# A change to a kernel

A Trainium2 kernel in Tile. Each change is traced through the code before it is run; then its result is given, and at the end why.

## The inputs

From the reference program:

~~~python
D_MODEL = 1024
BATCH = 1
SEQ = 1024
DEPTH = 2
MIX_WIDTH = D_MODEL
A_WIDTH = MIX_WIDTH // 2
B_WIDTH = MIX_WIDTH - A_WIDTH
A_HEADS = 4
A_V_HEAD = A_WIDTH // A_HEADS
A_QK_HEAD = A_V_HEAD // 2
B_HEAD = 64
B_Q_HEADS = B_WIDTH // B_HEAD
B_KV_HEADS = 2
B_REP = B_Q_HEADS // B_KV_HEADS
GRID_W = 64
ROPE_THETA = 10000.0
NUM_BUCKETS = 32
MAX_DISTANCE = 128
Q_BLOCK = 128
EPS = 1e-6
SPLIT_SIZES = [A_WIDTH, A_WIDTH, A_WIDTH, A_WIDTH,
               B_WIDTH, B_KV_HEADS * B_HEAD, B_KV_HEADS * B_HEAD, B_WIDTH]
IN_COLS = sum(SPLIT_SIZES)
SPLIT_POINTS = [int(v) for v in np.cumsum(SPLIT_SIZES)[:-1]]
D_MIX = D_MODEL
A_WIDTH_2 = D_MIX // 2
A_GROUPS = 8
A_GDIM = A_WIDTH_2 // A_GROUPS
CHUNK = 128
B_HEADS = 8
HEAD_DIM = (D_MIX - A_WIDTH_2) // B_HEADS
B_WIDTH_2 = B_HEADS * HEAD_DIM
IDX_HEADS = 8
IDX_DIM = HEAD_DIM
TOPK_MAX = 256
LN_EPS = 1e-5
ALPHA = (2.0 * DEPTH) ** 0.25
BETA = (8.0 * DEPTH) ** -0.25
D_IN = sum(SPLITS)
_drawn_inputs = setup_inputs
def setup_inputs(seed=0):
    out = dict(first_inputs(seed))
    for name, value in second_inputs(seed + 1).items():
        if name != "x":
            out[name + "_2"] = value
    return out
def setup_inputs(seed=0):
    import zlib
    import numpy as np
    out = dict(_drawn_inputs(seed))
    spreads = {}
    factors = {'q_norm_g': 8.0,
     'k_norm_g': 8.0,
     'v_norm_g_2': 31.692,
     'v_norm_b_2': 29.407,
     'b_spatial_2': 8.0}
    for name, (base, spread) in spreads.items():
        noise = np.random.default_rng([zlib.crc32(name.encode()), seed]).standard_normal(out[name].shape)
        drawn = base * np.exp(spread * noise) if base else spread * noise
        out[name] = __import__('jax').numpy.asarray(drawn.astype(out[name].dtype))
    for name, factor in factors.items():
        out[name] = (out[name] * factor).astype(out[name].dtype)
    return out
~~~

## The kernel

This version passes the check below. Parts that the changes do not touch are left out, as marked.

~~~python
import math
from collections import deque
from contextlib import ExitStack
import numpy as np
import concourse.bass as bass
import concourse.tile as tile
from concourse import mybir
from concourse._compat import with_exitstack
F32 = mybir.dt.float32
F32R = mybir.dt.float32r
I32 = mybir.dt.int32
AF = mybir.ActivationFunctionType
ALU = mybir.AluOpType
AX = mybir.AxisListType
PSUM = bass.MemoryType.PSUM
DRAM = bass.MemoryType.DRAM
D = 1024
S = 1024
KT = 8
# ... lines 20 to 27 stand in the diff
NEG = -1.0e30
BIG = 3.0e38
N_COLS = 3328
GW = 1920
GP = 2112
MM = 216
# ... lines 34 to 37 left out
def run_all(gen):
    for _ in gen:
        pass
def merge(primary, primary_cost, filler, filler_cost):
    done_p = done_f = 0.0
    ratio = filler_cost / max(primary_cost, 1.0)
    alive = filler is not None
    for c in primary:
        done_p += c
        while alive and done_f < done_p * ratio:
            try:
                done_f += next(filler)
            except StopIteration:
                alive = False
    if alive:
        run_all(filler)
class Kern:
    def __init__(self, ctx, tc, a, out):
# ... lines 56 to 61 stand in the diff
        self.ps_s = P(name="ps_s", bufs=2, space=PSUM)
        self.ps_b = P(name="ps_b", bufs=4, space=PSUM)
        self.dram = P(name="dram", bufs=1, space=DRAM)
# ... lines 65 to 75 stand in the diff
        return self.ps_s.tile([128, 1024], F32, tag="w", name=name)
    def rstd(self, v, n):
        nc = self.nc
        V = nc.vector
        y = self.st(n, name="rs_y")
        t = self.st(n, name="rs_t")
        vh = self.st(n, name="rs_v")
        V.tensor_scalar(y.bitcast(I32), v.bitcast(I32), -0.5, 1597463007.0, op0=ALU.mult, op1=ALU.add)
        V.tensor_scalar(vh, v, -0.5, None, op0=ALU.mult)
        for _ in range(3):
            V.tensor_tensor(t, y, y, op=ALU.mult)
            V.tensor_tensor(t, t, vh, op=ALU.mult)
            V.scalar_tensor_tensor(y, t, 1.5, y, op0=ALU.add, op1=ALU.mult)
        return y
    def split_pool(self, hi, lo, src):
        self.nc.gpsimd.tensor_scalar(hi, src, 1.0, 1.0, op0=ALU.mult, op1=ALU.mult)
        self.nc.gpsimd.tensor_tensor(lo, src, hi.bitcast(F32), op=ALU.subtract)
    def constants(self):
        nc, a = self.nc, self.a
        self.ident = self.consts.tile([128, 128], F32, name="ident")
# ... lines 96 to 100 left out
    def constants_late(self):
        nc, a = self.nc, self.a
        self.cos_a = self.block.tile([128, NT, 32], F32, name="cos_a")
        self.sin_a = self.block.tile([128, NT, 32], F32, name="sin_a")
# ... lines 105 to 120 left out
        nc.vector.tensor_reduce(sm, pr, axis=AX.X, op=ALU.add)
# ... lines 122 to 124 left out
        self.subg = []
# ... lines 126 to 152 left out
    def weights(self, wsrc, chunks):
        nc = self.nc
        raws, parts = {}, {}
        def load(i):
            c0, n = chunks[i]
            raws[i] = self.slot([128, KT, n], name="w_raw")
            nc.sync.dma_start(raws[i], wsrc[:, c0:c0 + n].rearrange("(k p) c -> p k c", p=128))
        def split(i):
            c0, n = chunks[i]
            hi = self.slot([128, KT, n], F32R, name="w_hi")
            lo = self.slot([128, KT, n], F32R, name="w_lo")
# ... lines 164 to 177 left out
    def project(self, wget, i, n, consume):
        nc = self.nc
        hi, lo = wget(i)
        for half in range(2):
            sl = slice(half * 512, half * 512 + 512)
            ps = self.bank(name="proj")
            for kt in range(KT):
                nc.tensor.matmul(ps[0:n], hi[:, kt, :], self.h_hi[kt][:, sl], start=kt == 0, stop=False)
                nc.tensor.matmul(ps[0:n], hi[:, kt, :], self.h_lo[kt][:, sl], start=False, stop=False)
                nc.tensor.matmul(ps[0:n], lo[:, kt, :], self.h_hi[kt][:, sl], start=False, stop=kt == KT - 1)
                if kt % 2 == 1:
                    if kt == KT - 1:
                        consume(half, ps)
                    yield 6 * MM
                    self.run_post()
    def later(self, steps, fn):
        self.post.append([steps, fn])
# ... lines 195 to 203 left out
    def put_q(self, qs, sl, ps, scale):
        nc = self.nc
        for c, (h, o) in enumerate(((slice(0, 64), slice(64, 128)), (slice(64, 128), slice(0, 64)))):
            nc.scalar.activation(qs[c][h, sl], ps[h], AF.Copy, scale=scale)
            nc.vector.scalar_tensor_tensor(qs[c][o, sl], ps[h], scale, qs[c].bitcast(F32)[h, sl],
                                           op0=ALU.mult, op1=ALU.subtract)
    def put_k(self, kd, kl, sl, ps):
        nc = self.nc
        for c, (h, o) in enumerate(((slice(0, 64), slice(64, 128)), (slice(64, 128), slice(0, 64)))):
            nc.scalar.activation(kd[c][h, sl], ps[h], AF.Copy)
            nc.scalar.activation(kd[c][o, sl], ps[h], AF.Copy)
            if isinstance(kl, list):
                nc.vector.tensor_tensor(kl[c][h, sl], ps[h], kd[c].bitcast(F32)[h, sl], op=ALU.subtract)
                nc.vector.tensor_tensor(kl[c][o, sl], ps[h], kd[c].bitcast(F32)[h, sl], op=ALU.subtract)
            else:
                nc.vector.tensor_tensor(kl[h, sl], ps[h], kd[c].bitcast(F32)[h, sl], op=ALU.subtract)
    def to_tokens(self, src, put):
        nc = self.nc
        for j in range(2):
            b = self.bank(name="tok").rearrange("p (t f) -> p t f", t=4)
            for i in range(4):
                t = 4 * j + i
                nc.tensor.transpose(b[:, i, :], src[:, t * 128:(t + 1) * 128], self.ident)
            put(j, b)
    def keep_raw(self, name):
        nc = self.nc
        raw = self.slot([128, S], name=name)
        def consume(half, ps):
            nc.scalar.copy(raw[:, half * 512:half * 512 + 512], ps)
        return raw, consume
    def gate_chunk(self, gate, scale=None):
        nc = self.nc
        def consume(half, ps):
            sl = slice(half * 512, half * 512 + 512)
            th = self.md([128, 512], name="th", tag="th")
            nc.scalar.activation(th, ps, AF.Tanh, scale=0.5)
            nc.vector.scalar_tensor_tensor(gate[:, sl], th, 1.0, ps, op0=ALU.add, op1=ALU.mult)
            if scale is not None:
                nc.gpsimd.tensor_scalar(gate[:, sl], gate[:, sl], scale, 1.0, op0=ALU.mult, op1=ALU.mult)
        return consume
# ... lines 244 to 247 left out
    def h_first(self, xt, t, g):
        nc = self.nc
        h = self.slot([128, D], name="nr_h")
        ss = self.st(1)
        nc.scalar.activation(h, xt, AF.Square, accum_out=ss)
        v = self.st(1)
        nc.vector.tensor_scalar(v, ss, 1.0 / D, EPS, op0=ALU.mult, op1=ALU.add)
        r = self.rstd(v, 1)
        nc.vector.tensor_scalar(h, xt, r, None, op0=ALU.mult)
        ts = slice(t * 128, t * 128 + 128)
        for j in range(2):
            b = self.bank(name="hT").rearrange("p (k f) -> p k f", k=4)
            for i in range(4):
                kt = 4 * j + i
                nc.tensor.transpose(b[:, i, :], h[:, kt * 128:kt * 128 + 128], self.ident)
            for i in range(4):
                kt = 4 * j + i
                gk = g[:, kt:kt + 1]
                nc.scalar.activation(self.h_hi[kt][:, ts], b[:, i, :], AF.Copy, scale=gk)
                nc.vector.scalar_tensor_tensor(self.h_lo[kt][:, ts], b[:, i, :], gk,
                                               self.h_hi[kt].bitcast(F32)[:, ts], op0=ALU.mult, op1=ALU.subtract)
# ... lines 269 to 330 stand in the diff
        yield from self.project(wget, i0, 128, consume)
        s.kd = [self.slot([128, S], F32R, name="g_kd") for _ in range(2)]
        s.kl = [self.slot([128, S], F32R, name="g_kl") for _ in range(2)]
        self.later(2, lambda: self.rope_rows(l, raw_k, self.kg[l], lambda sl, b: self.put_k(s.kd, s.kl, sl, b)))
        raw_v, consume = self.keep_raw("g_vT")
        yield from self.project(wget, i0 + 1, 128, consume)
        s.v = [self.slot([128, NT, 128], F32R, name="g_v") for _ in range(2)]
        def v_tok(j, b):
            js = slice(4 * j, 4 * j + 4)
            for g in range(2):
                hi, lo = s.v[g][:, js, 0:64], s.v[g][:, js, 64:128]
                nc.scalar.copy(hi, b[:, :, g * 64:g * 64 + 64])
                nc.vector.tensor_tensor(lo, b[:, :, g * 64:g * 64 + 64], hi.bitcast(F32), op=ALU.subtract)
        self.later(2, lambda: self.to_tokens(raw_v, v_tok))
    def proj_gqa(self, l, u, wget, i0):
        raw_q, consume = self.keep_raw("g_qT")
        yield from self.project(wget, i0, 128, consume)
        u.qs = [self.slot([128, S], F32R, name="g_q0"), self.slot([128, S], F32R, name="g_q1")]
        self.later(2, lambda: self.rope_rows(l, raw_q, self.qg[l], lambda sl, b: self.put_q(u.qs, sl, b, 0.125)))
        u.gate = self.slot([128, S], name="g_g")
        yield from self.project(wget, i0 + 1, 128, self.gate_chunk(u.gate))
        self.flush_post()
    def scores(self, ps, q, qrows, kd, kl, qb, n):
        nc = self.nc
        qc = slice(qb * 128, qb * 128 + 128)
        for c0 in range(0, n, 512):
            c = slice(c0, min(c0 + 512, n))
            nc.tensor.matmul(ps[:, c], q[:, qc], kd[:, c], start=True, stop=False)
            nc.tensor.matmul(ps[:, c], q[qrows, qc], kl[qrows, c], start=False, stop=True)
# ... lines 360 to 370 left out
    def attn_gqa(self, l, j, u, s, y_dram):
        nc = self.nc
        g = j // 2
        rows = (slice(0, 64), slice(64, 128))
        items = [(p, h, b) for p in range(4) for h in range(2) for b in range(2)]
        P, PT, Y = {}, {}, {}
        def stage_a(i):
# ... lines 378 to 380 left out
            nm, r = self.st(1), self.st(1)
            nc.vector.tensor_reduce(nm, ps, axis=AX.X, op=ALU.max, negate=True)
            pt = P[i] = self.slot([128, S], name="g_p")
            nc.scalar.activation(pt, ps, AF.Exp, bias=nm, accum_out=r)
            ri = self.st(1)
            nc.vector.reciprocal(ri, r)
            nc.gpsimd.tensor_scalar(pt, pt, ri, 0.5, op0=ALU.mult, op1=ALU.mult)
        def stage_b(i):
# ... lines 389 to 392 left out
            hi, lo = PT[p, h]
            self.flip(P.pop(i), 8, hi, lo, slice(b * 128, b * 128 + 128))
        def stage_c(i):
            p, h, b = items[i]
            hi, lo = PT.pop((p, h))
            po = self.bank(name="g_o")
# ... lines 399 to 407 left out
            nc.vector.tensor_tensor(y[rows[h]], po[0:64, 0:256], t, op=ALU.add)
            if h == 1:
                ps = slice(p * 256, p * 256 + 256)
                nc.gpsimd.tensor_tensor(y, y, u.gate[:, ps], op=ALU.mult)
# ... lines 412 to 414 left out
        for i in range(n + 4):
            if i < n:
                stage_a(i)
                yield 4 * MM
            if 0 <= i - 2 < n:
                stage_b(i - 2)
                yield 8 * 107
            if 0 <= i - 3 < n and items[i - 3][2] == 1:
                stage_c(i - 3)
                yield 16 * 109
# ... lines 425 to 431 stand in the diff
        P, PT, C = {}, {}, {}
# ... lines 433 to 455 stand in the diff
            P[i] = pt[0]
        def stage_b(i):
            p, b = items[i]
            if b == 0:
                PT[p] = ([self.slot([128, 4, 256], F32R, name="d_ph") for _ in range(2)],
                         [self.slot([128, 4, 256], F32R, name="d_pl") for _ in range(2)])
            hi, lo = PT[p]
            self.flip(P.pop(i), 8, hi, lo, slice(b * 128, b * 128 + 128))
        def stage_c(i):
            p, b = items[i]
# ... lines 466 to 475 stand in the diff
            nc.scalar.activation(sq, po, AF.Square)
            C[p] = (o, sq)
        def stage_d(i):
            p, b = items[i]
            o, sq = C[p]
            ps = self.bank(name="d_ss")
            for k in range(2):
                nc.tensor.matmul(ps[:, 2 * k:2 * k + 2], sq[:, 128 * k:128 * k + 128], self.ones2,
                                 start=True, stop=True)
            v = self.st(2)
            nc.vector.tensor_scalar(v, ps[:, 0:4].rearrange("p (k two) -> p k two", two=2)[:, :, 0],
                                    1.0 / 128, EPS, op0=ALU.mult, op1=ALU.add)
            r = self.rstd(v, 2)
            dh = self.md([128, 256], F32R, name="d_dh")
            dl = self.md([128, 256], F32R, name="d_dl")
# ... lines 491 to 508 left out
        for i in range(n + 6):
            if i < n:
                stage_a(i)
                yield 8 * MM
            if 0 <= i - 2 < n:
                stage_b(i - 2)
                yield 8 * 107
            if 0 <= i - 3 < n and items[i - 3][1] == 1:
                stage_c(i - 3)
                yield 24 * 109
            if 0 <= i - 4 < n and items[i - 4][1] == 1:
                stage_d(i - 4)
                yield 400
            if 0 <= i - 5 < n and items[i - 5][1] == 1:
                stage_e(i - 5)
                yield 2 * 109
# ... lines 525 to 547 stand in the diff
        banks = []
        for c in range(2):
            cs = slice(c * 512, c * 512 + 512)
            b = self.bank(name="out")
            for kt in range(KT):
                nc.tensor.matmul(b, hi[:, kt, :], self.wo_hi[kt][:, cs], start=kt == 0, stop=False)
                nc.tensor.matmul(b, hi[:, kt, :], self.wo_lo[kt][:, cs], start=False, stop=False)
                nc.tensor.matmul(b, lo[:, kt, :], self.wo_hi[kt][:, cs], start=False, stop=kt == KT - 1)
            banks.append(b)
        return banks
    def out_first(self, l, y_dram, x_src, x_dst, next_h):
        nc, a = self.nc, self.a
        pg = self.slot([128, D], name="pg")
        nc.sync.dma_start(pg, bcast(a["post_norm_g"][l], D))
        ys = {t: self.load_y(y_dram, t) for t in range(2)}
        pend = None
        for t in range(NT):
# ... lines 565 to 570 left out
            ss = self.st(2)
            for c in range(2):
                nc.scalar.activation(xn[:, c * 512:c * 512 + 512], banks[c], AF.Square, accum_out=ss[:, c:c + 1])
            v = self.st(1)
            nc.vector.tensor_tensor(v, ss[:, 0:1], ss[:, 1:2], op=ALU.add)
            nc.vector.tensor_scalar(v, v, 1.0 / D, EPS, op0=ALU.mult, op1=ALU.add)
            r = self.rstd(v, 1)
            for c in range(2):
                cs = slice(c * 512, c * 512 + 512)
# ... lines 580 to 584 left out
            pend = (t, xn)
        next_h(*pend)
    def first_layer(self, l, y_dram):
        a = self.a
# ... lines 589 to 595 stand in the diff
        wget = self.weights(w, chunks)
        self.post = []
        unit = [Ctx() for _ in range(8)]
        s = Ctx()
        PJ = 48 * MM
        def proj(k):
            if k < 4:
                return self.proj_diff(l, k, unit[k], wget, 4 * k), 4 * PJ
            def both():
                if k == 4:
# ... lines 606 to 611 stand in the diff
            return self.attn_gqa(l, k - 4, unit[k], s, y_dram), 16 * (4 * MM + 856) + 8 * 16 * 109
# ... lines 613 to 622 stand in the diff
        V = nc.vector
        self.cs_dram = [self.dram.tile([128, S], F32, name="cos2_d"), self.dram.tile([128, S], F32, name="sin2_d")]
        pi_ = self.slot([128, S], I32, name="pos_i")
        nc.sync.dma_start(pi_, bass.AP(tensor=a["positions_2"].tensor, offset=a["positions_2"].offset,
                                       ap=[[0, 128], [1, S]]))
        fs = self.block.tile([128, 2], F32, name="freq")
        nc.sync.dma_start(fs, a["freq"])
        ang = self.slot([128, S], name="ang")
        V.tensor_copy(ang, pi_)
        V.tensor_scalar(ang, ang, fs[:, 0:1], None, op0=ALU.mult)
        C1, C2 = 6.28125, 1.935307179586477e-3
        c2a = float(np.float32(np.round(C2 * 2.0 ** 22) / 2.0 ** 22))
        c2b = float(C2 - c2a)
        magic = 12582912.0
        for i, quarter in enumerate((0.25, 0.0)):
            n = self.slot([128, S], name="turns")
            V.tensor_scalar(n, ang, 1.0 / (2.0 * math.pi), quarter, op0=ALU.mult, op1=ALU.add)
            V.tensor_scalar(n, n, magic, None, op0=ALU.add)
            V.tensor_scalar(n, n, -magic, None, op0=ALU.add)
            r = self.slot([128, S], name="angr")
            V.scalar_tensor_tensor(r, n, -C1, ang, op0=ALU.mult, op1=ALU.add)
            V.scalar_tensor_tensor(r, n, -c2a, r, op0=ALU.mult, op1=ALU.add)
            V.scalar_tensor_tensor(r, n, -c2b, r, op0=ALU.mult, op1=ALU.add)
            if quarter:
                V.tensor_scalar(r, r, math.pi / 2, None, op0=ALU.add)
            else:
                V.tensor_scalar(r, r, fs[:, 1:2], None, op0=ALU.mult)
# ... lines 650 to 656 stand in the diff
        nc.sync.dma_start(c, a["c_2"][0].rearrange("(k p) -> p k", p=128))
        th = self.block.tile([128, KT], F32, name="c_th")
# ... lines 659 to 665 stand in the diff
                    w = self.slot([128, D], name="m_w")
                    nc.sync.dma_start(w, a["w_ada_2"][l, kt * 128:kt * 128 + 128, third * D:third * D + D])
                    if kt == 0:
# ... lines 669 to 675 stand in the diff
                row = self.slot([1, D], name="m_b")
# ... lines 677 to 683 stand in the diff
                    nc.tensor.matmul(b, self.ones_r, hi[:, cs], start=True, stop=False)
                    nc.tensor.matmul(b, self.ones_r, lo[:, cs], start=False, stop=True)
                    nc.vector.tensor_tensor(row[:, cs], row[:, cs], b[0:1], op=ALU.add)
                nc.sync.dma_start(self.mod_dram[l][third:third + 1, :], row)
    def constants_second(self):
        nc, a = self.nc, self.a
        self.cmask = self.block.tile([128, 256], F32, name="cmask")
# ... lines 691 to 693 left out
        self.zero_one = self.block.tile([128, 1], F32, name="zero_one")
        nc.vector.memset(self.zero_one, 1.0)
    def ln_stats(self, src, n):
        nc = self.nc
        k = n // 512
        bs = self.st(6 * k, name="bs")
# ... lines 700 to 706 left out
    def h_second(self, xt, t, scale, shift):
# ... lines 708 to 712 left out
        for j in range(2):
            b = self.bank(name="hT").rearrange("p (k f) -> p k f", k=4)
            for i in range(4):
                kt = 4 * j + i
                nc.tensor.transpose(b[:, i, :], h[:, kt * 128:kt * 128 + 128], self.ident)
            for i in range(4):
                kt = 4 * j + i
                x = self.md([128, 128], name="h2T", tag="h2T")
                nc.scalar.activation(x, b[:, i, :], AF.Identity, scale=scale[:, kt:kt + 1], bias=shift[:, kt:kt + 1])
                self.split_pool(self.h_hi[kt][:, ts], self.h_lo[kt][:, ts], x)
    def rope_cols(self, ps, sl, n, out):
        nc = self.nc
        sw = self.md([128, 512], name="sw", tag="th")
        for b in range(0, n, 64):
            nc.scalar.copy(sw[b:b + 32], ps[b + 32:b + 64])
            nc.scalar.copy(sw[b + 32:b + 64], ps[b:b + 32])
        nc.vector.tensor_tensor(out, ps[0:n], self.cos2[0:n, sl], op=ALU.mult)
        nc.gpsimd.tensor_tensor(sw[0:n], sw[0:n], self.sin2[0:n, sl], op=ALU.mult)
        nc.vector.tensor_tensor(out, out, sw[0:n], op=ALU.add)
# ... lines 732 to 738 stand in the diff
    def key_chunk(self, kd, kl, rest):
        nc = self.nc
# ... lines 741 to 757 stand in the diff
            rl = self.slot([128, n], name="i_r")
            nc.scalar.activation(rl, ps[:, 0:n], AF.Relu)
            if h == 0:
                nc.vector.tensor_scalar(sc, rl, wi[:, qb, 0:1], None, op0=ALU.mult)
# ... lines 762 to 769 stand in the diff
        m = len(qbs)
        best = self.block.tile([128, 8], I32, name="tk_best")
# ... lines 772 to 778 stand in the diff
            V.tensor_scalar(cand[:, 0:m], best[:, 0:m], mask, None, op0=ALU.bitwise_xor)
            for i, qb in enumerate(qbs):
                n = 128 * (qb + 1)
                V.tensor_scalar(junk[:, 0:n], scs[qb], cand.bitcast(F32)[:, i:i + 1], None, op0=ALU.is_ge,
                                op1=ALU.add, accum_out=cnt[:, i:i + 1])
                yield n / 0.96 + 130
            V.tensor_scalar(pred[:, 0:m], cnt[:, 0:m], TOPK - 0.5, None, op0=ALU.is_ge)
            V.copy_predicated(best[:, 0:m], pred[:, 0:m], cand[:, 0:m])
            yield 250
        for i, qb in enumerate(qbs):
            n = 128 * (qb + 1)
            sc, thr = scs[qb], best.bitcast(F32)[:, i:i + 1]
            need = self.st(1)
            V.tensor_scalar(junk[:, 0:n], sc, thr, None, op0=ALU.is_gt, op1=ALU.add, accum_out=need)
# ... lines 793 to 803 left out
    def sgu_weights(self, l):
        nc, a = self.nc, self.a
        raw = self.slot([128, 8, 128], name="ws_raw")
        nc.sync.dma_start(raw, a["w_spatial_2"][l].rearrange("g t s -> t g s"))
        nc.gpsimd.affine_select(raw, raw, pattern=[[0, 8], [-1, 128]], base=0, channel_multiplier=1,
# ... lines 809 to 811 left out
        def put(j, b):
            js = slice(4 * j, 4 * j + 4)
            nc.scalar.copy(self.ws_hi[:, js, :], b)
            nc.vector.tensor_tensor(self.ws_lo[:, js, :], b, self.ws_hi.bitcast(F32)[:, js, :], op=ALU.subtract)
        self.to_tokens(raw.rearrange("p g s -> p (g s)"), put)
        self.bs = self.block.tile([128, 8], F32, name="b_s", tag="b_s")
        nc.sync.dma_start(self.bs, a["b_spatial_2"][l].rearrange("g t -> t g"))
    def sgu_rows(self, l, vt, stats):
        nc, a = self.nc, self.a
        mv = self.block.tile([128, NT, 2], F32, name="v_mv", tag="v_mv")
        for t in range(NT):
            nc.vector.bn_aggr(mv[:, t, :], stats[:, t].rearrange("p j s -> p (j s)"))
# ... lines 824 to 831 stand in the diff
        for j in range(4):
            x = vt[j]
            js = slice(j * 128, j * 128 + 128)
            for t in range(NT):
                nc.vector.tensor_scalar(x[:, t, :], x[:, t, :], mv[:, t, 0:1], r[:, t:t + 1],
                                        op0=ALU.subtract, op1=ALU.mult)
            nc.gpsimd.tensor_tensor(x, x, gb[:, None, js].to_broadcast([128, NT, 128]), op=ALU.mult)
            nc.gpsimd.tensor_tensor(x, x, bb[:, None, js].to_broadcast([128, NT, 128]), op=ALU.add)
            hi = self.slot([128, NT, 128], F32R, name="vn_hi")
            lo = self.slot([128, NT, 128], F32R, name="vn_lo")
            self.split_pool(hi, lo, x)
            mx = self.slot([128, NT, 128], name="mixed")
            for i in range(2):
                g = 2 * j + i
                gs = slice(i * 64, i * 64 + 64)
# ... lines 847 to 853 left out
    def proj_sgu(self, l, wget, i0, y_dram):
# ... lines 855 to 858 left out
        for j in range(4):
            raw, consume = self.keep_raw("vT")
# ... lines 861 to 869 left out
        for j in range(4):
            gate = self.slot([128, S], name="za")
# ... lines 872 to 886 left out
    def proj_keys(self, u, wget, i0):
        nc = self.nc
        u.kd = self.slot([128, S], F32R, name="s_kd")
        u.kl = self.slot([128, S], F32R, name="s_kl")
        raw = self.slot([64, S], name="s_vT")
# ... lines 892 to 903 left out
        u.qs = [self.slot([128, S], F32R, name="s_q0"), self.slot([128, S], F32R, name="s_q1")]
        yield from self.project(wget, i0, 128, self.q_chunk(u.qs))
        u.gate = self.slot([128, S], name="s_g")
        yield from self.project(wget, i0 + 1, 128, self.gate_chunk(u.gate))
        self.flush_post()
    def attn_sparse(self, hp, u, s, masks, y_dram):
        nc = self.nc
        rows = (slice(0, 64), slice(64, 128))
        items = [(p, h, b) for p in range(4) for h in range(2) for b in range(2)]
        P, PT, Y = {}, {}, {}
        def stage_a(i):
            p, h, b = items[i]
            qb = 2 * p + b
# ... lines 917 to 919 left out
            nm, r = self.st(1), self.st(1)
# ... lines 921 to 923 left out
            pt = P[i] = self.slot([128, n], name="s_p")
            nc.scalar.activation(pt, ps[:, 0:n], AF.Exp, bias=nm, scale=-1.0, accum_out=r)
            ri = self.st(1)
            nc.vector.reciprocal(ri, r)
            nc.gpsimd.tensor_scalar(pt, pt, ri, 0.5, op0=ALU.mult, op1=ALU.mult)
        def stage_b(i):
# ... lines 930 to 934 left out
            hi, lo = PT[p, h]
            self.flip(P.pop(i), 2 * p + b + 1, hi, lo, slice(b * 128, b * 128 + 128))
        def stage_c(i):
            p, h, b = items[i]
            hi, lo = PT.pop((p, h))
            po = self.bank(name="s_o")
# ... lines 941 to 968 left out
    def second_layer(self, l, y_dram):
        nc, a = self.nc, self.a
        chunks = [(3200, 72)] + [(2688 + 128 * j, 128) for j in range(4)]
# ... lines 972 to 977 left out
        wget = self.weights(a["w_in_2"][l], chunks)
# ... lines 979 to 982 left out
        ki = self.slot([128, S], F32R, name="i_kd")
        kil = self.slot([128, S], F32R, name="i_kl")
        wr = self.slot([8, S], name="i_wT")
        wi = self.block.tile([128, NT, 8], F32, name="i_w", tag="i_w")
        def rest(sl, ps):
            nc.scalar.copy(wr[:, sl], ps[64:72])
        run_all(self.project(wget, 0, 72, self.key_chunk(ki, kil, rest)))
        def w_tok():
            b = self.bank(name="i_wt")
            for t in range(NT):
                nc.tensor.transpose(b[:, 8 * t:8 * t + 8], wr[:, t * 128:t * 128 + 128], self.ident[0:8, 0:8])
            nc.vector.tensor_scalar(wi.rearrange("p t h -> p (t h)"), b[:, 0:64], 8.0 ** -0.5, None, op0=ALU.mult)
        self.later(2, w_tok)
        qi = []
        for j in range(4):
# ... lines 998 to 1017 stand in the diff
        nc.sync.dma_start(gate, bcast(self.mod_dram[l][2], D))
        nc.sync.dma_start(lg, bcast(a["ln_g_2"][l], D))
        nc.sync.dma_start(lb, bcast(a["ln_b_2"][l], D))
        ys = {t: self.load_y(y_dram, t) for t in range(2)}
        pend = None
        for t in range(NT):
            xt = self.slot([128, D], name="xres2")
            nc.sync.dma_start(xt, x_src[t * 128:t * 128 + 128, :])
            banks = self.out_tile(ys.pop(t))
            if t + 2 < NT:
                ys[t + 2] = self.load_y(y_dram, t + 2)
            xn = self.slot([128, D], name="xn2")
            for c in range(2):
                cs = slice(c * 512, c * 512 + 512)
                nc.vector.tensor_tensor(xn[:, cs], banks[c], gate[:, cs], op=ALU.mult)
# ... lines 1033 to 1043 left out
def tile_two_blocks(ctx, tc, a, out, dbg=None):
# ... lines 1045 to 1048 left out
    with tc.tile_pool(name="block1", bufs=1) as k.block:
        g = k.col_gain(a["pre_norm_g"][0], "pre_g0")
        k.new_h()
        for t in range(NT):
            xt = k.slot([128, D], name="x_in")
# ... lines 1054 to 1064 stand in the diff
                g = k.col_gain(a["pre_norm_g"][l + 1], f"pre_g{l + 1}")
                nh = lambda t, xn, g=g: k.h_first(xn, t, g)
            else:
                sh, sc = k.col_gain(k.mod_dram[0][0], "shift0"), k.col_gain(k.mod_dram[0][1], "scale0")
                nh = lambda t, xn, sc=sc, sh=sh: k.h_second(xn, t, sc, sh)
            k.out_first(l, y_dram, x, x_new, nh)
            x = x_new
    with tc.tile_pool(name="block2", bufs=1) as k.block:
        k.constants_second()
        for l in range(DEPTH):
            y_dram = k.dram.tile([D, S], F32, name=f"y2_{l}")
            k.second_layer(l, y_dram)
            if l + 1 < DEPTH:
                x_new = k.dram.tile([S, D], F32, name=f"x2_{l}")
                k.new_h()
                sh, sc = k.col_gain(k.mod_dram[1][0], "shift1"), k.col_gain(k.mod_dram[1][1], "scale1")
# ... lines 1081 to 1086 left out
def shape_constants():
    c = {"ident": np.eye(128, dtype=np.float32)}
    rows = np.repeat(np.arange(16, dtype=np.float32), 64)
# ... lines 1090 to 1120 left out
~~~

## The check

Each version is built for the chip and then run in the instruction-level simulator with its race detector on. The run must end, and the outputs must be finite and agree with the reference within bounds. A version can fail by a data race, a semaphore race, a deadlock, NaN or inf, wrong values, a read of memory that it has not written, or a refusal by the build. The simulator fills memory that was never written with NaN and refuses most reads of bytes that still belong to an earlier tile. Tile gives a tile its slot at its first write; tiles of one tag take their slots in the order in which the code first writes them, while other ready work may be reordered; a deadlock over slots is found when the kernel is built.

## Change 1, to the kernel above

~~~diff
--- before.py
+++ after.py
@@ -20,8 +20,9 @@
 NT = 8
 DEPTH = 2
 EPS = 1e-6
-N_SLOTS = 43
-MID_BUFS = {"md": 8, "y": 3, "th": 3, "h2T": 4, "ro": 2, "vg": 1, "vb": 1}
+N_SLOTS = 39
+N_PAIRS = 3
+MID_BUFS = {"md": 7, "y": 3, "th": 4, "h2T": 2}
 LN_EPS = 1e-5
 ALPHA = (2.0 * DEPTH) ** 0.25
 TOPK = 256
@@ -56,6 +57,7 @@
         self.tc, self.nc, self.a, self.out = tc, tc.nc, a, out
         P = lambda **k: ctx.enter_context(tc.tile_pool(**k))
         self.slots = P(name="slots", bufs=N_SLOTS)
+        self.pairs = P(name="pairs", bufs=N_PAIRS)
         self.consts = P(name="consts", bufs=1)
         self.small = P(name="small", bufs=24)
         self.mid = P(name="mid", bufs=4)
@@ -65,11 +67,12 @@
         self.block = None
     def slot(self, shape, dt=F32, name="slot"):
         return self.slots.tile(shape, dt, tag="s", name=name)
+    def pair(self, shape, dt=F32, name="pair"):
+        return self.pairs.tile(shape, dt, tag="p", name=name)
     def st(self, n, dt=F32, name="st"):
         return self.small.tile([128, n], dt, tag="st", name=name, padded_shape=[128, 16])
     def md(self, shape, dt=F32, name="md", tag="md"):
-        pool = self.mid if tag in ("md", "y", "th", "h2T") else self.block
-        return pool.tile(shape, dt, tag=tag, name=name, bufs=MID_BUFS[tag])
+        return self.mid.tile(shape, dt, tag=tag, name=name, bufs=MID_BUFS[tag])
     def bank(self, shape=(128, 512), name="bank"):
         return self.ps_b.tile(list(shape), F32, tag="b", name=name)
     def wide(self, name="wide"):
@@ -269,62 +272,73 @@
     def new_h(self):
         self.h_hi = [self.slot([128, S], F32R, name="h_hi") for _ in range(KT)]
         self.h_lo = [self.slot([128, S], F32R, name="h_lo") for _ in range(KT)]
+    def with_side(self, gen, cost, side, n):
+        done = taken = 0
+        for c in gen:
+            yield c
+            done += c
+            while taken < n * done / cost:
+                taken += 1
+                next(side, None)
     def proj_diff(self, l, hd, u, wget, i0):
         nc = self.nc
-        u.qs = [self.slot([128, S], F32R, name="d_q0"), self.slot([128, S], F32R, name="d_q1")]
-        yield from self.project(wget, i0, 128, lambda half, ps: self.put_q(
-            u.qs, slice(half * 512, half * 512 + 512), ps, 0.125))
+        raw, consume = self.keep_raw("d_vT")
+        yield from self.project(wget, i0, 128, consume)
+        u.v = self.pair([128, NT, 256], F32R, name="d_v")
+        def v_tok(j, b):
+            v = u.v[:, 4 * j:4 * j + 4, :]
+            nc.scalar.copy(v[:, :, 0:128], b)
+            nc.vector.tensor_tensor(v[:, :, 128:256], b, v.bitcast(F32)[:, :, 0:128], op=ALU.subtract)
+        self.later(2, lambda: self.to_tokens(raw, v_tok))
+        u.gate = self.slot([128, S], name="d_g")
+        yield from self.project(wget, i0 + 1, 128, self.gate_chunk(u.gate, self.subg[l]))
         u.kd = [self.slot([128, S], F32R, name="d_k0"), self.slot([128, S], F32R, name="d_k1")]
         u.kl = self.slot([128, S], F32R, name="d_kl")
-        yield from self.project(wget, i0 + 1, 128, lambda half, ps: self.put_k(
+        yield from self.project(wget, i0 + 2, 128, lambda half, ps: self.put_k(
             u.kd, u.kl, slice(half * 512, half * 512 + 512), ps))
-        raw, consume = self.keep_raw("d_vT")
-        yield from self.project(wget, i0 + 2, 128, consume)
-        u.v = [self.slot([128, 4, 256], F32R, name="d_v0"), self.slot([128, 4, 256], F32R, name="d_v1")]
-        def v_tok(j, b):
-            nc.scalar.copy(u.v[j][:, :, 0:128], b)
-            nc.vector.tensor_tensor(u.v[j][:, :, 128:256], b, u.v[j].bitcast(F32)[:, :, 0:128], op=ALU.subtract)
-        self.later(2, lambda: self.to_tokens(raw, v_tok))
-        u.gate = self.slot([128, S], name="d_g")
-        yield from self.project(wget, i0 + 3, 128, self.gate_chunk(u.gate, self.subg[l]))
+        u.qs = [self.slot([128, S], F32R, name="d_q0"), self.slot([128, S], F32R, name="d_q1")]
+        yield from self.project(wget, i0 + 3, 128, lambda half, ps: self.put_q(
+            u.qs, slice(half * 512, half * 512 + 512), ps, 0.125))
         self.flush_post()
     def rope_rows(self, l, raw, g, done):
         nc = self.nc
         qt = self.slot([128, NT, 128], name="r_q")
         sq = self.slot([128, NT, 128], name="r_sq")
+        ta = self.slot([128, NT, 2, 32], name="r_ta")
+        q4 = qt.rearrange("p t (h d) -> p (t h) d", d=64)
+        qp = qt.rearrange("p t (h i two) -> p t h i two", h=2, two=2)
+        op = sq.rearrange("p t (h i two) -> p t h i two", h=2, two=2)
         def take(j, b):
             nc.scalar.copy(qt[:, 4 * j:4 * j + 4, :], b)
             nc.scalar.activation(sq[:, 4 * j:4 * j + 4, :], b, AF.Square)
-        self.to_tokens(raw, take)
-        q4 = qt.rearrange("p t (h d) -> p (t h) d", d=64)
-        ss = self.st(16)
-        nc.vector.tensor_reduce(ss, sq.rearrange("p t (h d) -> p (t h) d", d=64), axis=AX.X, op=ALU.add)
-        v = self.st(16)
-        nc.vector.tensor_scalar(v, ss, 1.0 / 64, EPS, op0=ALU.mult, op1=ALU.add)
-        r = self.rstd(v, 16)
-        nc.vector.tensor_tensor(q4, q4, r[:, :, None].to_broadcast([128, 16, 64]), op=ALU.mult)
-        nc.gpsimd.tensor_tensor(q4, q4, g[:, None, :].to_broadcast([128, 16, 64]), op=ALU.mult)
-        o = sq
-        qp = qt.rearrange("p t (h i two) -> p t h i two", h=2, two=2)
-        op = o.rearrange("p t (h i two) -> p t h i two", h=2, two=2)
-        ta = self.slot([128, NT, 2, 32], name="r_ta")
-        for h in range(2):
-            x0, x1 = qp[:, :, h, :, 0], qp[:, :, h, :, 1]
-            o0, o1 = op[:, :, h, :, 0], op[:, :, h, :, 1]
-            th = ta[:, :, h, :]
-            nc.vector.tensor_tensor(o0, x0, self.cos_a, op=ALU.mult)
-            nc.gpsimd.tensor_tensor(th, x1, self.sin_a, op=ALU.mult)
-            nc.vector.tensor_tensor(o0, o0, th, op=ALU.subtract)
-            nc.vector.tensor_tensor(o1, x0, self.sin_a, op=ALU.mult)
-            nc.gpsimd.tensor_tensor(th, x1, self.cos_a, op=ALU.mult)
-            nc.vector.tensor_tensor(o1, o1, th, op=ALU.add)
+        def norm():
+            ss = self.st(16)
+            nc.vector.tensor_reduce(ss, sq.rearrange("p t (h d) -> p (t h) d", d=64), axis=AX.X, op=ALU.add)
+            v = self.st(16)
+            nc.vector.tensor_scalar(v, ss, 1.0 / 64, EPS, op0=ALU.mult, op1=ALU.add)
+            r = self.rstd(v, 16)
+            nc.vector.tensor_tensor(q4, q4, r[:, :, None].to_broadcast([128, 16, 64]), op=ALU.mult)
+            nc.gpsimd.tensor_tensor(q4, q4, g[:, None, :].to_broadcast([128, 16, 64]), op=ALU.mult)
+        def turn(h, i):
+            t = (self.cos_a, self.sin_a)
+            th = ta[:, :, i, :]
+            nc.vector.tensor_tensor(op[:, :, h, :, i], qp[:, :, h, :, 0], t[i], op=ALU.mult)
+            nc.gpsimd.tensor_tensor(th, qp[:, :, h, :, 1], t[1 - i], op=ALU.mult)
+        def close(h, i):
+            nc.vector.tensor_tensor(op[:, :, h, :, i], op[:, :, h, :, i], ta[:, :, i, :],
+                                    op=ALU.add if i else ALU.subtract)
         def back():
             for j in range(2):
                 b = self.bank(name="rope")
                 for i in range(4):
-                    nc.tensor.transpose(b[:, i * 128:(i + 1) * 128], o[:, 4 * j + i, :], self.ident)
+                    nc.tensor.transpose(b[:, i * 128:(i + 1) * 128], sq[:, 4 * j + i, :], self.ident)
                 done(slice(j * 512, j * 512 + 512), b)
-        self.later(8, back)
+        self.to_tokens(raw, take)
+        self.later(2, norm)
+        for h in range(2):
+            self.later(4 + 2 * h, lambda h=h: (turn(h, 0), turn(h, 1)))
+            self.later(6 + 2 * h, lambda h=h: (close(h, 0), close(h, 1)))
+        self.later(10, back)
     def proj_kv(self, l, s, wget, i0):
         nc = self.nc
         raw_k, consume = self.keep_raw("g_kT")
@@ -425,7 +439,7 @@
     def attn_diff(self, l, hd, u, y_dram):
         nc = self.nc
         rows = (slice(0, 64), slice(64, 128))
-        G = self.block.tile([128, GW], F32, name="Gb", tag="Gb")
+        G = self.pair([128, GW], name="Gb")
         g = self.g_dram[hd]
         nc.sync.dma_start(G, bass.AP(tensor=g.tensor, offset=g.offset + 127, ap=[[GP - 1, 128], [1, GW]]))
         items = [(p, b) for p in range(4) for b in range(2)]
@@ -433,23 +447,20 @@
         def stage_a(i):
             p, b = items[i]
             qb = 2 * p + b
-            pt, r = [], []
-            S2 = []
+            ps, nm, r, pt = [], [], [], []
             for c in range(2):
-                ps = self.wide("d_s")
-                self.scores(ps, u.qs[c], rows[c], u.kd[c], u.kl, qb, S)
-                S2.append(ps)
+                ps.append(self.wide("d_s"))
+                self.scores(ps[c], u.qs[c], rows[c], u.kd[c], u.kl, qb, S)
             for c in range(2):
-                ps = S2[c]
-                nm, rr = self.st(1), self.st(1)
-                nc.vector.tensor_tensor_reduce(ps, ps, G[:, 896 - 128 * qb:1920 - 128 * qb], -1.0, BIG,
-                                               op0=ALU.add, op1=ALU.min, accum_out=nm)
-                e = self.slot([128, S], name="d_p")
-                nc.scalar.activation(e, ps, AF.Exp, bias=nm, scale=-1.0, accum_out=rr)
-                ri = self.st(1)
-                nc.vector.reciprocal(ri, rr)
-                pt.append(e)
-                r.append(ri)
+                nm.append(self.st(1))
+                nc.vector.tensor_tensor_reduce(ps[c], ps[c], G[:, 896 - 128 * qb:1920 - 128 * qb], -1.0, BIG,
+                                               op0=ALU.add, op1=ALU.min, accum_out=nm[c])
+            for c in range(2):
+                pt.append(self.slot([128, S], name="d_p"))
+                r.append(self.st(1))
+                nc.scalar.activation(pt[c], ps[c], AF.Exp, bias=nm[c], scale=-1.0, accum_out=r[c])
+            for c in range(2):
+                nc.vector.reciprocal(r[c], r[c])
             nc.gpsimd.tensor_scalar(pt[0], pt[0], r[0], 1.0, op0=ALU.mult, op1=ALU.mult)
             nc.gpsimd.tensor_scalar(pt[1], pt[1], r[1], self.neg_lam[l], op0=ALU.mult, op1=ALU.mult)
             nc.gpsimd.tensor_tensor(pt[0], pt[0], pt[1], op=ALU.add)
@@ -466,10 +477,10 @@
             hi, lo = PT.pop(p)
             po = self.bank(name="d_o")[:, 0:256]
             for kt in range(8):
-                v, j, k = u.v[kt // 4], kt // 4, kt % 4
-                nc.tensor.matmul(po, v[:, k, 0:128], hi[j][:, k, :], start=kt == 0, stop=False)
-                nc.tensor.matmul(po, v[:, k, 0:128], lo[j][:, k, :], start=False, stop=False)
-                nc.tensor.matmul(po, v[:, k, 128:256], hi[j][:, k, :], start=False, stop=kt == 7)
+                v, j, k = u.v[:, kt, :], kt // 4, kt % 4
+                nc.tensor.matmul(po, v[:, 0:128], hi[j][:, k, :], start=kt == 0, stop=False)
+                nc.tensor.matmul(po, v[:, 0:128], lo[j][:, k, :], start=False, stop=False)
+                nc.tensor.matmul(po, v[:, 128:256], hi[j][:, k, :], start=False, stop=kt == 7)
             o = self.md([128, 256], name="d_os")
             sq = self.md([128, 256], name="d_sq")
             nc.scalar.copy(o, po)
@@ -525,23 +536,28 @@
     def load_w_out(self, w):
         nc = self.nc
         self.wo_hi, self.wo_lo = [], []
+        raws = []
+        def load(kt):
+            raws.append(self.slot([128, D], name="wo_raw"))
+            nc.sync.dma_start(raws[kt], w[kt * 128:kt * 128 + 128, :])
+        load(0)
         for kt in range(KT):
-            raw = self.slot([128, D], name="wo_raw")
-            nc.sync.dma_start(raw, w[kt * 128:kt * 128 + 128, :])
+            if kt + 1 < KT:
+                load(kt + 1)
             hi = self.slot([128, D], F32R, name="wo_hi")
             lo = self.slot([128, D], F32R, name="wo_lo")
-            self.split_pool(hi, lo, raw)
+            self.split_pool(hi, lo, raws[kt])
             self.wo_hi.append(hi)
             self.wo_lo.append(lo)
-            yield 0
+            yield 1.0
     def load_y(self, y_dram, t):
         nc = self.nc
         raw = self.slot([128, KT, 128], name="y_raw")
         nc.sync.dma_start(raw, y_dram[:, t * 128:t * 128 + 128].rearrange("(k p) t -> p k t", p=128))
-        hi = self.slot([128, KT, 128], F32R, name="y_hi")
-        lo = self.slot([128, KT, 128], F32R, name="y_lo")
-        self.split_pool(hi, lo, raw)
-        return hi, lo
+        y = self.pair([128, 2, KT, 128], F32R, name="y_hl")
+        nc.scalar.copy(y[:, 0], raw)
+        nc.gpsimd.tensor_tensor(y[:, 1], raw, y.bitcast(F32)[:, 0], op=ALU.subtract)
+        return y[:, 0], y[:, 1]
     def out_tile(self, yt):
         nc = self.nc
         hi, lo = yt
@@ -589,7 +605,7 @@
         w = a["w_in"][l]
         chunks = []
         for hd in range(4):
-            chunks += [(hd * 128, 128), (512 + hd * 128, 128), (1024 + hd * 128, 128), (1536 + hd * 128, 128)]
+            chunks += [(1024 + hd * 128, 128), (1536 + hd * 128, 128), (512 + hd * 128, 128), (hd * 128, 128)]
         chunks += [(2560, 128), (2688, 128)]
         for j in range(4):
             chunks += [(2048 + j * 128, 128), (2816 + j * 128, 128)]
@@ -606,6 +622,7 @@
                     yield from self.proj_kv(l, s, wget, 16)
                 yield from self.proj_gqa(l, unit[k], wget, 18 + 2 * (k - 4))
             return both(), (4 if k == 4 else 2) * PJ
+        ada = self.modulation(l)
         def attn(k):
             if k < 4:
                 return self.attn_diff(l, k, unit[k], y_dram), 8 * (8 * MM + 856) + 4 * (2616 + 618)
@@ -613,10 +630,12 @@
         run_all(proj(0)[0])
         for k in range(8):
             g, c = attn(k)
+            if 4 <= k < 7:
+                g = self.with_side(g, c, ada, 27.0 / 3)
             if k < 7:
                 merge(g, c, *proj(k + 1))
             else:
-                merge(g, c, self.load_w_out(a["w_out"][l]), 1.0)
+                merge(g, c, self.load_w_out(a["w_out"][l]), 8.0)
             unit[k] = None
     def tables_second(self):
         nc, a = self.nc, self.a
@@ -650,7 +669,7 @@
             V.tensor_scalar(r, r, 3.1415925, -3.1415925, op0=ALU.min, op1=ALU.max)
             nc.scalar.activation(r, r, AF.Sin)
             nc.sync.dma_start(self.cs_dram[i], r)
-    def modulation(self):
+    def modulation_start(self):
         nc, a = self.nc, self.a
         self.mod_dram = [self.dram.tile([3, D], F32, name=f"mod{l}") for l in range(DEPTH)]
         c = self.block.tile([128, KT], F32, name="c_raw")
@@ -659,7 +678,10 @@
         nc.scalar.activation(th, c, AF.Tanh, scale=0.5)
         nc.vector.scalar_tensor_tensor(th, th, 1.0, c, op0=ALU.add, op1=ALU.mult)
         nc.vector.tensor_scalar(th, th, 0.5, None, op0=ALU.mult)
-        for l in range(DEPTH):
+        self.cond = th
+    def modulation(self, l):
+        nc, a, th = self.nc, self.a, self.cond
+        if True:
             for third in range(3):
                 acc = self.slot([128, D], name="m_acc")
                 for kt in range(KT):
@@ -669,7 +691,7 @@
                         nc.vector.tensor_scalar(acc, w, th[:, 0:1], None, op0=ALU.mult)
                     else:
                         nc.vector.scalar_tensor_tensor(acc, w, th[:, kt:kt + 1], acc, op0=ALU.mult, op1=ALU.add)
-                    yield 1200
+                    yield 1.0
                 hi = self.slot([128, D], F32R, name="m_hi")
                 lo = self.slot([128, D], F32R, name="m_lo")
                 self.split_pool(hi, lo, acc)
@@ -677,7 +699,7 @@
                 nc.sync.dma_start(row, a["b_ada_2"][l:l + 1, third * D:third * D + D])
                 if third == 1:
                     nc.vector.tensor_scalar(row, row, 1.0, None, op0=ALU.add)
-                yield 1200
+                yield 1.0
                 for i in range(2):
                     cs = slice(i * 512, i * 512 + 512)
                     b = self.bank(name="mod")
@@ -732,7 +754,7 @@
     def q_chunk(self, qs):
         def consume(half, ps):
             sl = slice(half * 512, half * 512 + 512)
-            r = self.md([128, 512], name="ro", tag="ro")
+            r = self.md([128, 512], name="ro", tag="th")
             self.rope_cols(ps, sl, 128, r)
             self.put_q(qs, sl, r, 0.125)
         return consume
@@ -741,17 +763,16 @@
         def consume(half, ps):
             sl = slice(half * 512, half * 512 + 512)
             rest(sl, ps)
-            r = self.md([128, 512], name="ro", tag="ro")
+            r = self.md([128, 512], name="ro", tag="th")
             self.rope_cols(ps, sl, 64, r[0:64])
             for o in (slice(0, 64), slice(64, 128)):
                 nc.scalar.copy(kd[o, sl], r[0:64])
                 nc.vector.tensor_tensor(kl[o, sl], r[0:64], kd.bitcast(F32)[0:64, sl], op=ALU.subtract)
         return consume
-    def index_scores(self, qb, qi, ki, kil, wi):
+    def index_scores(self, sc, qb, qi, ki, kil, wi):
         nc = self.nc
         n = 128 * (qb + 1)
         rows = (slice(0, 64), slice(64, 128))
-        sc = self.slot([128, n], name="i_sc")
         for h in range(8):
             ps = self.wide("i_s")
             self.scores(ps, qi[h // 2][h % 2], rows[h % 2], ki, kil, qb, n)
@@ -762,8 +783,7 @@
             else:
                 nc.vector.scalar_tensor_tensor(sc, rl, wi[:, qb, h:h + 1], sc, op0=ALU.mult, op1=ALU.add)
         nc.vector.tensor_tensor(sc[:, n - 128:n], sc[:, n - 128:n], self.cmask[:, 128:256], op=ALU.add)
-        return sc
-    def top_masks(self, scs):
+    def top_masks(self, scs, junk):
         nc = self.nc
         V = nc.vector
         qbs = sorted(scs)
@@ -772,7 +792,6 @@
         cand = self.block.tile([128, 8], I32, name="tk_cand")
         cnt = self.block.tile([128, 8], F32, name="tk_cnt")
         pred = self.block.tile([128, 8], I32, name="tk_pred")
-        junk = self.slot([128, S], name="tk_junk")
         V.memset(best, -1)
         for bit in range(31, -1, -1):
             mask = -1 if bit == 31 else 1 << bit
@@ -824,8 +843,8 @@
         v = self.st(8)
         nc.vector.tensor_scalar(v, mv[:, :, 1], LN_EPS, None, op0=ALU.add)
         r = self.rstd(v, 8)
-        gb = self.md([128, 512], name="v_g", tag="vg")
-        bb = self.md([128, 512], name="v_b", tag="vb")
+        gb = self.slot([128, 512], name="v_g")
+        bb = self.slot([128, 512], name="v_b")
         nc.sync.dma_start(gb, bcast(a["v_norm_g_2"][l], 512))
         nc.sync.dma_start(bb, bcast(a["v_norm_b_2"][l], 512))
         self.mixed = []
@@ -998,20 +1017,29 @@
             qi.append([self.slot([128, S], F32R, name="i_q0"), self.slot([128, S], F32R, name="i_q1")])
             run_all(self.project(wget, 1 + j, 128, self.q_chunk(qi[j])))
         self.flush_post()
-        scs = {qb: self.index_scores(qb, qi, ki, kil, wi) for qb in range(2, NT)}
+        scs = {}
+        for group in ((7, 6), (5, 4, 3), (2,)):
+            p = self.pair([128, 2048], name="i_sc")
+            c = 0
+            for qb in group:
+                scs[qb] = p[:, c:c + 128 * (qb + 1)]
+                c += 128 * (qb + 1)
+            junk = p[:, 1024:2048]
+        for qb in range(2, NT):
+            self.index_scores(scs[qb], qb, qi, ki, kil, wi)
         unit = [Ctx() for _ in range(4)]
         s = Ctx()
         def middle():
             yield from self.proj_sgu(l, wget, 5, y_dram)
             yield from self.proj_keys(s, wget, 17)
             yield from self.proj_pair(unit[0], wget, 18)
-        merge(middle(), 15 * 48 * MM, self.top_masks(scs), 205000.0)
+        merge(middle(), 15 * 48 * MM, self.top_masks(scs, junk), 205000.0)
         for hp in range(4):
             g = self.attn_sparse(hp, unit[hp], s, scs, y_dram)
             if hp < 3:
                 merge(g, 25000.0, self.proj_pair(unit[hp + 1], wget, 20 + 2 * hp), 2 * 48 * MM)
             else:
-                merge(g, 25000.0, self.load_w_out(a["w_out_2"][l]), 1.0)
+                merge(g, 25000.0, self.load_w_out(a["w_out_2"][l]), 8.0)
     def out_second(self, l, y_dram, x_src, x_dst, next_h):
         nc, a = self.nc, self.a
         gate, lg, lb = (self.slot([128, D], name=n) for n in ("o_gate", "o_g", "o_b"))
@@ -1054,11 +1082,12 @@
             nc.sync.dma_start(xt, x[t * 128:t * 128 + 128, :])
             k.h_first(xt, t, g)
         k.constants_late()
-        k.tables_second()
-        run_all(k.modulation())
+        k.modulation_start()
         for l in range(DEPTH):
             y_dram = k.dram.tile([D, S], F32, name=f"y{l}")
             k.first_layer(l, y_dram)
+            if l == 0:
+                k.tables_second()
             x_new = k.dram.tile([S, D], F32, name=f"x{l}")
             k.new_h()
             if l + 1 < DEPTH:
~~~

### Trace

1. Hunks in order.
- `N_SLOTS` 43→39, `N_PAIRS = 3`; md 8→7, th 3→4, h2T 4→2; ro, vg, vb dropped.
- New SBUF pool `pairs`, tag "p"; `md` always uses `mid`.
- `with_side` added; `proj_diff` reordered v, gate, k, q; `u.v` is one pair [128,8,256].
- `rope_rows` split into deferred `norm`, `turn`, `close`, `back`; `ta` indexed by i.
- `attn_diff`: `G` is a pair; stage_a regrouped, reciprocal in place; stage_c indexes `u.v[:, kt, :]`.
- `load_w_out` prefetches one raw; `load_y` writes a pair [128,2,8,128].
- Chunk order changed; `modulation(l)` runs as a side stream in k=4..6.
- "ro" tiles take tag "th"; `scs` and `junk` live in three pairs; `gb`, `bb` are slots.
- `tables_second` moves after `first_layer(0)`.

2. Space, per partition. The largest printed slot is 4096 B, so slots shrink by 16384 B. A pair is 8192 B (256×8×4; `G` 7680; y 8192; i_sc 8192), so 24576 B are added. mid: md −1024, th +2048, h2T −1024, net 0. Outside the block pools the growth is 8192 B. block1 loses `Gb`, 7680 B: net +512 B there. block2 loses ro 4096, vg 2048, vb 2048: net 0. The total cannot be formed from the printed lines; growth is at most 512 B.

3. Chunk order. Head hd: 1024+ (v), 1536+ (gate), 512+ (k), 0+ (q), matching `i0` to `i0 + 3` in `proj_diff`. `v_tok(j)` writes tokens 4j..4j+3, hi columns 0:128, lo 128:256; stage_c reads kt 0..7 with the same split. Indices agree.

4. Do three pairs suffice in block 1? First writes: v0 (proj 0), G0 (first step of attn 0), v1 (filler inside attn 0). Three live. G1 needs a free slot: G0's last reader is stage_a(7) of attn 0, v0's is stage_c, both before attn 1 in code. v2 then takes the other freed slot. Head 3: v3, G3, and proj 4 uses no pair. In `out_first`, ys[0], ys[1] are live; the middle is left out, but `out_second` loads t+2 after `out_tile(ys.pop(t))`: at most three. Closed by those releases.

5. Pairs in block 2. Groups: (7,6) 1024+896=1920; (5,4,3) 768+640+512=1920; (2,) 384. All ≤2048. `junk` ends as the last pair's 1024:2048, disjoint from `scs[2]` at 0:384. `index_scores` writes qb=2 (third tile) first, then 3 (second), 6 (first): not creation order, but all three slots are free once the last `out_tile` of the previous stage has read its y pairs, and order follows first writes. `sc` is written whole at h==0; `junk` is an output in the printed lines, and 793–803 are left out. The next pair users, `load_y`, come after `attn_sparse`. No cycle.

6. Rope values. `turn(h,0)`: o0=x0·cos, ta[0]=x1·sin; `close`: subtract. `turn(h,1)`: o1=x0·sin, ta[1]=x1·cos; add. Same as before. Delays: norm 2, turn0 4, close0 and turn1 both 6, close1 8, back 10. Does turn1 overwrite `ta` before close0 reads it? Append order is norm, turn0, close0, turn1, close1, back, so first-in order puts close0 first. `run_post` and `flush_post` (195–203) are left out. `sq` is read by `norm` before turn overwrites it.

7. Does `back` land before its readers? Each `project` has 8 steps. For q: `rope_rows` fires at step 2 of the gate projection, leaving 6; the rest falls to `flush_post()`, in append order, and no new entry nests. The old `later(8, back)` likewise went beyond the 6. For k at k=4: fired at step 2 of the v projection, back at step 12, inside the q projection, well before attn 4.

8. Does `modulation(l)` finish? Yields per layer: 3×(8+1)=27; the last third's matmuls and DMA need a 28th `next`. `with_side` with n=9: cost = 16×(864+856)+8×16×109 = 27520+13952 = 41472. Yielded: 16×864 + 16×856 + 8×1744 = 41472. At the end `n*done/cost` = 9.0, taken stops at 9: 27 calls over three heads, one short if the tail has no code-side help. The last line `taken < n * done / cost` runs after the final `yield c`, when `merge` resumes the generator, so 9 are reached, not more. The 27th call returns at the `yield 1.0` after the `row` load of third 2. The following loop (two matmul pairs, the add, `dma_start(self.mod_dram[l][2:3], row)`) runs only on a 28th call.

9. Check of the count. Calls 1–8: kt 0..7 of third 0. Call 9: split, row load, yield. Call 10: third 0's matmuls and store, then kt 0 of third 1. Call 18: yield of third 1. Call 19: stores row 1. Call 27: yield of third 2. Is `ada` drained elsewhere? `first_layer` is printed from `ada = self.modulation(l)` to `unit[k] = None`; `ada` appears only in `with_side(g, c, ada, 27.0 / 3)` for k=4,5,6; k=7 uses `load_w_out`. Could float rounding give a tenth call? 9.0×41472/41472 is exact. Could attn_gqa yield more than its cost? The printed loop has n=16 items (`n` itself is set in left-out lines 412–414), stage_c for the 8 items with b==1, the three yields counted above; other yields are not printed and the stages are plain functions. So taken=9 per head. Rows 0 and 1 (shift, scale) are stored; row 2 of `mod_dram[0]` and `mod_dram[1]` is never written.

10. Who reads row 2? `out_second`: `nc.sync.dma_start(gate, bcast(self.mod_dram[l][2], D))`, then `tensor_tensor(xn[:, cs], banks[c], gate[:, cs], op=ALU.mult)`. The DRAM tile's bytes 8192..12287 were never written. The DMA reads unwritten memory at layer 0 of block 2, on every schedule. Either the read is refused, or NaN fill reaches `gate`, `xn` and the output.

11. Remaining places. `m_hi`, `m_lo`, `row` of third 2 are written without readers; they release at once. Tag "th" with 4 bufs: `r` and `sw` take two per half. ScalarE writing F32R in `load_y` is the form `put_q` uses; the Trainium skill does not say more on it. In-place `reciprocal(r[c], r[c])` is a full overlap on [128,1]. `cs_dram` is written after layer 0, before block 2. The peak of 39 slots, with `acc` and `w` now live beside attention, cannot be counted with the flip and weights lines left out; a build deadlock stays possible, not shown.

12. Weighing. The certain fault is the unwritten `mod_dram[l][2]`. A slot deadlock would come earlier but is only possible. The check lists a read of unwritten memory as its own failure, yet the stated refusal covers bytes of an earlier tile, while never-written memory is filled with NaN. This is a fresh DRAM tile, so the DMA's read should meet the NaN fill. The forecast is NaN, with a flagged unwritten read as the near alternative.

Verdict before the run: it produces NaN or inf (chance of passing: 5 in 100).

### Result

The version produced NaN or inf.

~~~text
NonfiniteError: mod0_552 has 131072 nan elements, 100%
~~~

## Trying a fix

Steps 8 to 10 found it. `mod0` is `mod_dram[0]`, and 131072 = 128×1024 is its unwritten row 2 broadcast into `gate`; the suffix 552 is not derivable here. `ada` needs its 28th resumption in both layers, so the repair drains it after the merge at `k == 6`.

~~~diff
--- before.py
+++ after.py
@@ -635,4 +635,6 @@
             if k < 7:
                 merge(g, c, *proj(k + 1))
+                if k == 6:
+                    run_all(ada)
             else:
                 merge(g, c, self.load_w_out(a["w_out"][l]), 8.0)
~~~

After 27 calls the drain runs only the last third's four matmuls, two adds and the store of row 2, for each layer. It allocates no new slot and takes two PSUM banks in turn, after the projection and attention have issued theirs. `m_hi`, `m_lo` and `row` now get their readers before `load_w_out`. The remaining risk is a fault in block 2 that the NaN hid, so a pass is likely. Chance of passing: 89 in 100.

The patched version passed the check.

The pass confirms that one more resumption of `ada` removes the NaN; the patched version was not run on a chip. It cures the fault and keeps the side stream, giving up only the pacing of its last steps. `28.0 / 3` in `with_side` would also reach the store, untried. The forecast's "now get their readers" is wrong for `m_hi`: `split_pool` already reads it to form `lo`.

## Why change 1 failed

The rule comes from the code: a generator runs the lines after its last `yield` only on one more `next`, so a stream with a store behind that `yield` needs one call more than it has yields.

Before the change, `run_all(k.modulation())` protected the same read in `out_second`, because it drained the generator before the layers began.

A chip would be harmed too (not run): `gate` would hold leftover DRAM bytes, and they multiply `banks[c]`.

The trace in hindsight. Steps 8 to 10 decided it; their counts recount correctly. Step 11 is false in "`m_hi`, `m_lo`, `row` of third 2 are written without readers": `split_pool` reads `hi.bitcast(F32)` to form `lo`, so `m_hi` has one reader. Its "release at once" was a guess about the builder. Step 12 forecast NaN correctly; the message names the DRAM tile, so the NaN was found at the DMA's read, not in `gate` or `xn`. Steps 6 and 7 rested on the left-out `run_post` and `flush_post`, step 9 on the left-out `n`. The failing version built, so no slot deadlock arose with 39 slots and 3 pairs; the patched version passes with the rope order of the change.

To carry over. When a generator that was drained by `run_all` becomes a side stream advanced by a counted number of `next` calls, count its yields and check that the code after the last `yield` still runs; it needs one call more than there are yields.
